# A change to a kernel

A Trainium2 kernel in Tile for eight cores. Each change is traced through the code before it is run; then its result is given, and at the end why.

## The inputs

From the reference program:

~~~python
D_MODEL = 1024
BATCH = 1
SEQ = 1024
DEPTH = 2
HEAD_DIM = 64
BLOCK = 128
WINDOW = 128
GRID_W = 64
A_HEADS = 6
A_KV_HEADS = 2
B_HEADS = 6
B_KV_HEADS = 2
C_HEADS = 6
C_V_DIM = 2 * HEAD_DIM
X_HEADS = 4
MEM_LEN = 256
REL_HEADS = 6
REL_BUCKETS = 32
REL_MAX_DIST = 128
ROPE_THETA = 10000.0
EPS = 1e-6
NEG_INF = -1e30
N_EVEN = (DEPTH + 1) // 2
N_ODD = DEPTH // 2
EVEN_MIX = (A_HEADS + B_HEADS + X_HEADS) * HEAD_DIM
ODD_MIX = C_HEADS * C_V_DIM + X_HEADS * HEAD_DIM
EVEN_SPLITS = (A_HEADS * HEAD_DIM, A_KV_HEADS * HEAD_DIM, A_KV_HEADS * HEAD_DIM,
               B_HEADS * HEAD_DIM, B_KV_HEADS * HEAD_DIM, B_KV_HEADS * HEAD_DIM,
               X_HEADS * HEAD_DIM, EVEN_MIX)
ODD_SPLITS = (C_HEADS * HEAD_DIM, C_HEADS * HEAD_DIM, C_HEADS * HEAD_DIM, C_HEADS * HEAD_DIM,
              C_HEADS * C_V_DIM, X_HEADS * HEAD_DIM, ODD_MIX)
EVEN_IN = sum(EVEN_SPLITS)
ODD_IN = sum(ODD_SPLITS)
kernel_name = "hybrid_window_axial_diff_encoder"
def setup_float32(seed: int = 0) -> dict:
    key = jax.random.key(0)
    ks = jax.random.split(key, 21)
    f32 = jnp.float32
    nrm = lambda k, shape, s: jax.random.normal(k, shape, f32) * s
    gain = lambda k, shape: 1.0 + 0.02 * jax.random.normal(k, shape, f32)
    dinv = D_MODEL ** -0.5
    return {
        "x": nrm(ks[0], (BATCH, SEQ, D_MODEL), 1.0),
        "mem": nrm(ks[1], (BATCH, MEM_LEN, D_MODEL), 1.0),
        "rel_bias": nrm(ks[2], (REL_BUCKETS, REL_HEADS), 0.5),
        "mem_norm": gain(ks[3], (D_MODEL,)),
        "final_norm": gain(ks[4], (D_MODEL,)),
        "even_norm": gain(ks[5], (N_EVEN, D_MODEL)),
        "even_w_in": nrm(ks[6], (N_EVEN, D_MODEL, EVEN_IN), dinv),
        "even_sink": nrm(ks[7], (N_EVEN, A_HEADS), 1.0),
        "even_q_norm": gain(ks[8], (N_EVEN, HEAD_DIM)),
        "even_k_norm": gain(ks[9], (N_EVEN, HEAD_DIM)),
        "even_w_mem_kv": nrm(ks[10], (N_EVEN, D_MODEL, 2 * X_HEADS * HEAD_DIM), dinv),
        "even_w_out": nrm(ks[11], (N_EVEN, EVEN_MIX, D_MODEL), EVEN_MIX ** -0.5),
        "odd_norm": gain(ks[12], (N_ODD, D_MODEL)),
        "odd_w_in": nrm(ks[13], (N_ODD, D_MODEL, ODD_IN), dinv),
        "odd_lambda_q1": nrm(ks[14], (N_ODD, HEAD_DIM), 0.1),
        "odd_lambda_k1": nrm(ks[15], (N_ODD, HEAD_DIM), 0.1),
        "odd_lambda_q2": nrm(ks[16], (N_ODD, HEAD_DIM), 0.1),
        "odd_lambda_k2": nrm(ks[17], (N_ODD, HEAD_DIM), 0.1),
        "odd_subln": gain(ks[18], (N_ODD, C_V_DIM)),
        "odd_w_mem_kv": nrm(ks[19], (N_ODD, D_MODEL, 2 * X_HEADS * HEAD_DIM), dinv),
        "odd_w_out": nrm(ks[20], (N_ODD, ODD_MIX, D_MODEL), ODD_MIX ** -0.5),
    }
def setup_float32(seed=0):
    import zlib
    import numpy as np
    out = dict(_drawn_inputs(seed))
    spreads = {}
    factors = {'mem_norm': 8.0,
     'final_norm': 23.778,
     'even_norm': 8.0,
     'even_sink': 8.0,
     'even_q_norm': 8.0,
     'even_k_norm': 8.0,
     'odd_norm': 4.071,
     'odd_lambda_q1': 200.0,
     'odd_subln': 200.0}
    for name, (base, spread) in spreads.items():
        noise = np.random.default_rng([zlib.crc32(name.encode()), seed]).standard_normal(out[name].shape)
        drawn = base * np.exp(spread * noise) if base else spread * noise
        out[name] = __import__('jax').numpy.asarray(drawn.astype(out[name].dtype))
    for name, factor in factors.items():
        out[name] = (out[name] * factor).astype(out[name].dtype)
    return out
def setup_inputs():
    return {k: jnp.asarray(v).astype(jnp.bfloat16) for k, v in setup_float32(0).items()}
~~~

## The kernel

This version passes the check below. Parts that the changes do not touch are left out, as marked.

~~~python
import math
from contextlib import ExitStack
import ml_dtypes
import numpy as np
import concourse.bass as bass
from concourse import mybir
from concourse.libnrt import PhysicalAddress, get_dma_mask_from_physical, logical_to_physical_core_id
F32 = mybir.dt.float32
BF16 = mybir.dt.bfloat16
F16 = mybir.dt.float16
ALU = mybir.AluOpType
ACTF = mybir.ActivationFunctionType
AX = mybir.AxisListType
PSUM = bass.MemoryType.PSUM
DRAM = bass.MemoryType.DRAM
NEG = -1e30
EPS = 1e-6
GROUPS = [list(range(8))]
LAM_INIT = 0.8 - 0.6 * math.exp(-0.3)
LINE = 2560
WL = 1664
def input_shard_spec():
    c8 = ("core_a", "core_b", "hbm")
    return {
        "x": (None, c8, None),
        "even_w_mem_kv": (None, None, c8),
        "odd_w_mem_kv": (None, None, c8),
    }
def _bucket(rel):
    n = np.abs(rel)
    nf = np.maximum(n, 1).astype(np.float32)
    large = 8 + (
        np.log(nf / np.float32(8)) / np.float32(math.log(16.0)) * np.float32(8)
    ).astype(np.int32)
    large = np.minimum(large, 15)
    return np.where(rel > 0, 16, 0) + np.where(n < 8, n, large)
def _onehot():
    m = np.zeros((33, LINE), np.float32)
    for x in range(2048):
        m[int(_bucket(np.array(1023 - x))), x] = 1.0
    for x in range(2048, 2560):
        rel = 255 - (x - 2048)
        row = int(_bucket(np.array(rel))) if abs(rel) <= 128 else 32
        m[row, x] = 1.0
    return m.astype(ml_dtypes.bfloat16)
# ... lines 46 to 55 left out
def chip_of(arm):
    rank = arm.logical % 8
    return rank, [
        PhysicalAddress.from_phys(logical_to_physical_core_id(arm.logical - rank + q, 0)) for q in range(8)
    ]
def kernel(tc, ins, outs):
    nc = tc.nc
    ET = mybir.EngineType
    with tc.manual_schedule(engines={ET.PE, ET.Activation, ET.DVE, ET.Pool, ET.SP}):
        _body(tc, nc, ins, outs[0])
def _body(tc, nc, ins, out):
    V, S, T, G = nc.vector, nc.scalar, nc.tensor, nc.gpsimd
    P = 128
# ... lines 69 to 76 left out
    with ExitStack() as es:
        cp = es.enter_context(tc.tile_pool(name="cp", bufs=1))
        wp = es.enter_context(tc.tile_pool(name="wp", bufs=2))
        ps_s = es.enter_context(tc.tile_pool(name="ps_s", bufs=2, space=PSUM))
        ps_t = es.enter_context(tc.tile_pool(name="ps_t", bufs=2, space=PSUM))
        ps_o = es.enter_context(tc.tile_pool(name="ps_o", bufs=2, space=PSUM))
        dp = es.enter_context(tc.tile_pool(name="dp", bufs=1, space=DRAM))
        def ctile(shape, dt, name, tag=None):
            return cp.tile(shape, dt, name=name, tag=tag or name)
        def s_tile(shape=(128, 1024)):
            return ps_s.tile(list(shape), F32, name="s", tag="s")
        def t_tile(shape, dt):
            return ps_t.tile(list(shape), dt, name="t", tag="t")
        def o_tile(n=512):
            return ps_o.tile([128, n], F32, name="o", tag="o")
        ld = nc.sync.dma_start
        win = ctile([128, 2, 384], F16, "win", "m5")
        ev = ctile([128, 8, 384], F16, "ev", "eva")
# ... lines 95 to 105 left out
        w0kv = ctile([128, 8, 512], BF16, "w0kv", "t8")
        w0q = ctile([128, 8, 1024], BF16, "w0q", "wq")
        w0g = ctile([128, 8, 1024], BF16, "w0g", "wg")
        mb = ctile([128, 2, 1024], BF16, "mb", "m3")
        wm = ctile([128, 8, 128], BF16, "wm")
        w0d = ins["even_w_in"][0, :, :].rearrange("(k p) c -> p k c", p=128)
        w1d = ins["odd_w_in"][0, :, :].rearrange("(k p) c -> p k c", p=128)
        def ldw(dst, o, src, a, b, step):
            for k in range(0, 8, step):
                ld(out=dst[:, k:k + step, o:o + b - a], in_=src[:, k:k + step, a:b])
        def send(cc, sem, dst, src):
            inc = cc.remote_dma_broadcast_einops(dst, src, remote_sem=sem, repeat="R p f -> S p R f")
            cc.wait_inc(sem, inc, acquire=[dst])
        ld(out=xb[:], in_=ins["x"][0, :, :])
        V.memset(tab[:], NEG)
        warm = ctile([128, 512], F16, "warm", "q32")
        V.memset(warm[:], 0.0)
        S.dma_start(out=idb[:], in_=idb_d[:, :])
        S.dma_start(out=gn[0:8, :], in_=ins["even_norm"][0, :].rearrange("(k p) -> k p", p=128))
        S.dma_start(out=tab[0:32, :], in_=ins["rel_bias"][:, :])
        mhalf = ctile([128, 16], F32, "mhalf")
        G.memset(mhalf[:], -0.5)
        G.dma_start(out=gn[8:16, :], in_=ins["mem_norm"][:].rearrange("(k p) -> k p", p=128))
        G.dma_start(out=idh[:], in_=id_d[:, :])
        G.dma_start(out=gqk[:, 0, :], in_=ins["even_q_norm"][0:1, :].to_broadcast([128, 64]))
        G.dma_start(out=gqk[:, 1, :], in_=ins["even_k_norm"][0:1, :].to_broadcast([128, 64]))
        G.memset(win[:], 0.0)
        ones = ctile([128, 128], F16, "ones")
        G.memset(ones[:], 1.0)
        es0 = es.enter_context(ExitStack())
        cc0 = es0.enter_context(
            tc.collective(replica_groups=GROUPS, shared_outs=[win[:], ev[:], evm[:]], sems=3)
        )
        ld(out=oh[:, 1152:WL], in_=oh_d[:, 2048:LINE])
        ldw(w0kv, 0, w0d, 384, 640, 4)
        pid_s = nc.sync.partition_id()
        ld(out=rope[:].rearrange("p a b -> p (a b)"), in_=rope_d[bass.ds(pid_s * 128, 128), :])
        ldw(w0q, 0, w0d, 0, 384, 4)
        wps = o_tile()
        def warm_pe(n, new=False):
            w = o_tile() if new else wps
            for _ in range(n):
                T.matmul(w[:], ones[:] if new else warm[:, 0:128], wo0[:, 0, 0:512] if new else warm[:], start=True, stop=True)
        def pow_mhalf(dst, src, w):
            G.tensor_tensor(dst, src, mhalf[:, 0:w], op=ALU.pow)
        def rsqrt_mean(dst, ss, n, w):
            V.tensor_scalar(dst, ss, 1.0 / n, EPS, op0=ALU.mult, op1=ALU.add)
            pow_mhalf(dst, dst, w)
        def sumsq(src, dst):
            junk = wp.tile([128, 1024], F16, name="junk", tag="e", bufs=4)
            S.activation(junk[:], src, ACTF.Square, accum_out=dst)
        def copy_out(eng, dst, src):
            if eng is S:
                S.activation(dst, src, ACTF.Copy)
            else:
                eng.tensor_copy(dst, src)
        warm_pe(4)
# ... lines 163 to 165 left out
        sumsq(xb[:], ssx[:, 0:1])
        gT = ctile([128, 16], F32, "gT")
        tp = t_tile([128, 8, 128], BF16)
        for k in range(8):
            T.transpose(tp[:, k, :], xb[:, k * 128:(k + 1) * 128], idb[:])
        gp = t_tile([128, 16], BF16)
        T.transpose(gp[:], gn[:], idb[0:16, 0:16])
        V.tensor_copy(gT[:], gp[:])
        hi0 = ctile([128, 8, 128], F16, "hi0", "n1")
        lo0 = ctile([128, 8, 128], F16, "lo0", "n2")
        xT = ctile([128, 8, 128], BF16, "xT", "yT")
        V.tensor_copy(xT[:], tp[:])
        V.tensor_scalar(rx[:, 0:1], ssx[:, 0:1], 1.0 / 1024, EPS, op0=ALU.mult, op1=ALU.add)
        pow_mhalf(rx[:, 0:1], rx[:, 0:1], 1)
        for k in range(8):
            if k % 3 == 2:
                G.tensor_scalar(hi0[:, k, :], xT[:, k, :], gT[:, k:k + 1], None, op0=ALU.mult)
            else:
                S.activation(hi0[:, k, :], xT[:, k, :], ACTF.Copy, scale=gT[:, k:k + 1])
        biasA = ctile([128, 6, 384], BF16, "biasA", "m6")
        line_sb = ctile([6, WL], BF16, "line_sb", "m2")
        line_d = dp.tile([6, 1152], BF16, name="line_d")
        lineA_d = dp.tile([6, 512], BF16, name="lineA_d")
        def bias_line(a, b, n):
            lp = o_tile()
            T.matmul(lp[0:6, 0:b - a], tab[:], oh[:, a:b], start=True, stop=True)
            copy_out(V if n else S, line_sb[:, a:b], lp[0:6, 0:b - a])
            warm_pe(n)
        bias_line(1152, WL, 3)
        ld(out=lineA_d[:], in_=line_sb[:, 1152:WL])
        ldw(w0kv, 256, w0d, 1024, 1280, 4)
        ldw(w0q, 384, w0d, 640, 1024, 4)
        for k in range(8):
            V.scalar_tensor_tensor(
                lo0[:, k, :], xT[:, k, :], gT[:, k:k + 1], hi0[:, k, :], op0=ALU.mult, op1=ALU.subtract
            )
        V.tensor_scalar(rx8[:, 0:1], rx[:, 0:1], 0.125, None, op0=ALU.mult)
# ... lines 203 to 212 left out
        paym = ctile([128, 384], F16, "paym")
        def proj_hi(ps, w, a, b, klo):
            for k in range(8):
                T.matmul(ps[:, 0:b - a], hi0[:, k, :], w[:, k, a:b], start=(k == 0), stop=(k == 7 and klo == 0))
        def proj_lo(ps, w, a, klo):
            for k in range(8):
                T.matmul(ps[:, 0:klo], lo0[:, k, :], w[:, k, a:a + klo], start=False, stop=(k == 7))
        def rope_combine(dst, t1, t2):
            d = dst.rearrange("p h (s t q) -> p (h s) t q", s=2, t=2)
            a = t1.rearrange("p h (s t q) -> p (h s) t q", s=2, t=2)
            b = t2.rearrange("p h (s t q) -> p (h s) t q", s=2, t=2)
            V.tensor_tensor(d[:, :, 0, :], a[:, :, 0, :], b[:, :, 1, :], op=ALU.subtract)
            V.tensor_tensor(d[:, :, 1, :], b[:, :, 0, :], a[:, :, 1, :], op=ALU.add)
# ... lines 226 to 232 left out
        def k_T(a, dst):
            tk = t_tile([128, 2, 128], F16)
            for i in range(2):
                T.transpose(tk[:, i, :], kst[:, a + i, :, :].rearrange("p a b -> p (a b)"), idh[:])
            V.tensor_copy(dst, tk[:].rearrange("p a b -> p (a b)"))
        qT = ctile([128, 16, 2, 128], F16, "qT", "t8")
        def q_split(src, nh):
            qs = wp.tile([128, 6, 2, 2, 64], F16, name="qs", tag="qs", bufs=2)
            V.tensor_copy(qs[:, 0:nh, 0, 0, :], src)
            V.tensor_tensor(qs[:, 0:nh, 1, 0, :], src, qs[:, 0:nh, 0, 0, :], op=ALU.subtract)
            G.tensor_copy(qs[:, 0:nh, 0, 1, :], qs[:, 0:nh, 0, 0, :])
            G.tensor_copy(qs[:, 0:nh, 1, 1, :], qs[:, 0:nh, 1, 0, :])
            return qs
        def q_T(qs, a, n, h0, eng):
            tq = t_tile([128, n, 2, 128], F16)
            for j in range(n):
                for hl in range(2):
                    T.transpose(tq[:, j, hl, :], qs[:, a + j, hl, :, :].rearrange("p a b -> p (a b)"), idh[:])
            copy_out(eng, qT[:, h0:h0 + n, :, :], tq[:])
        mw = ctile([128, 2, 8, 256], BF16, "mw", "t12")
        mT = mw[:, 0, :, :]
        wmg = mw[:, 1, :, :].rearrange("p k (a c) -> p a k c", a=2)
        tms = [None, None]
        def mem_T(kk):
            tms[kk] = t_tile([128, 4, 256], BF16)
            for k in range(4):
                for t in range(2):
                    c = (kk * 4 + k) * 128
                    T.transpose(tms[kk][:, k, t * 128:(t + 1) * 128], mb[:, t, c:c + 128], idb[:])
        def mem_copy(kk, eng):
            copy_out(eng, mT[:, kk * 4:kk * 4 + 4, :], tms[kk][:])
        nsink = ctile([128, 6], F32, "nsink")
        y0 = ctile([128, 1024], F16, "y0", "n3")
        def exp_rows(dst, src, nm, l, scale=1.0):
            S.activation(dst, src, ACTF.Exp, bias=nm, scale=scale, accum_out=l)
        def e_tile():
            return wp.tile([128, 1024], F16, name="e", tag="e", bufs=4)
        def et_tile():
            return wp.tile([128, 8, 128], F16, name="et", tag="et", bufs=3)
        def probs_T(e, nt, eng):
            tt = t_tile([128, 8, 128], F16)
            for t in range(nt):
                T.transpose(tt[:, t, :], e[:, t * 128:(t + 1) * 128], idh[:])
            et = et_tile()
            copy_out(eng, et[:, 0:nt, :], tt[:, 0:nt, :])
            return et
        def run_units(units, lag_t, lag_pv, after=()):
# ... lines 280 to 293 left out
        def nothing(st=None):
            return st
        def scale_gate(yt, o, r, sg, yc, nh, eng=G):
            n = nh * 64
            tmp = wp.tile([128, 6, 64], F32, name="ftmp", tag="ftmp", bufs=1)
            V.tensor_tensor(
                tmp[:, 0:nh, :], o[:, 0:n].rearrange("p (h c) -> p h c", h=nh),
                r.unsqueeze(2).to_broadcast([128, nh, 64]), op=ALU.mult,
            )
            eng.tensor_tensor(
                yt[:, yc:yc + n], tmp[:, 0:nh, :].rearrange("p h c -> p (h c)"), sg[:, yc:yc + n], op=ALU.mult
            )
        def gate_unit(hT, wf, rhalf, sg):
            x = [None] * 3
            def s(j):
                if j == 0:
                    x[0] = s_tile()
                for k in range(8):
                    T.matmul(
                        x[0][:, j * 512:(j + 1) * 512], hT[:, k, :], wf()[:, k, j * 512:j * 512 + 512],
                        start=(k == 0), stop=(k == 7),
                    )
            def act():
                x[1] = wp.tile([128, 1024], F32, name="th", tag="big", bufs=2)
                S.activation(x[1][:], x[0][:], ACTF.Tanh, scale=rhalf)
                x[2] = wp.tile([128, 1024], F32, name="zr", tag="big", bufs=2)
                S.activation(x[2][:], x[0][:], ACTF.Copy, scale=rhalf)
            def stt():
                V.scalar_tensor_tensor(sg[:], x[1][:], 1.0, x[2][:], op0=ALU.add, op1=ALU.mult)
            return s, act, stt
        def cross_unit(qTf, mkTf, mvf, sg, yt, k=None):
            lx = wp.tile([128, 4], F32, name="xl", tag="xl")
            def s():
                xs = s_tile((128, 4, 256)) if k is None else None
                xs = [xs[:, 0:2, :], xs[:, 2:4, :]] if k is None else [t_tile([128, 2, 256], F32) for _ in range(2)]
                mx = wp.tile([128, 4], F32, name="xmx", tag="xmx")
                for h in range(4):
                    terms = qTf(h)
                    for i, lh in enumerate(terms):
                        T.matmul(
                            xs[h // 2][:, h % 2, :], lh, mkTf(h), start=(i == 0), stop=(i == len(terms) - 1)
                        )
                for j in range(2):
                    V.tensor_reduce(mx[:, 2 * j:2 * j + 2], xs[j][:], axis=AX.X, op=ALU.max, negate=True)
                return xs, mx
            def ex(x):
                xs, mx = x
                e = e_tile()
                for h in range(4):
                    exp_rows(e[:, h * 256:(h + 1) * 256], xs[h // 2][:, h % 2, :], mx[:, h:h + 1], lx[:, h:h + 1])
                return e
            def t(e):
                return probs_T(e, 8, V)
            def pv(et):
                o = o_tile()
                for h in range(4):
                    for t in range(2):
                        T.matmul(
                            o[:, h * 64:h * 64 + 64], et[:, h * 2 + t, :], mvf(h, t), start=(t == 0), stop=(t == 1)
                        )
                V.reciprocal(lx[:], lx[:])
                if k is not None:
                    V.tensor_scalar(lx[:], lx[:], k, None, op0=ALU.mult)
                scale_gate(yt, o, lx[:], sg, 768, 4, V if k is None else G)
            return s, ex, t, pv
        sg0 = ctile([128, 1024], F32, "sg0", "m4")
        nmA = ctile([128, 6], F32, "nmA")
        lA = ctile([128, 6], F32, "lA")
        seA = ctile([128, 6], F32, "seA")
        oA = [None]
        def a_unit(hp):
            a = hp * 2
            def s():
                sp = s_tile((128, 2, 512))
                for j in range(2):
                    h = a + j
                    kv = h // 3
                    sj = sp[:, j, 0:384].rearrange("p (b c) -> p b c", b=3)
                    c = kv * 128
                    for hl in range(2):
# ... lines 374 to 380 left out
                sa = wp.tile([128, 2, 384], F32, name="sa", tag="big", bufs=2)
                for j in range(2):
                    h = a + j
                    V.tensor_tensor_reduce(
                        sa[:, j, :], sp[:, j, 0:384], biasA[:, h, ::-1], -1.0, 3e38, ALU.add, ALU.min, nmA[:, h:h + 1]
                    )
                V.tensor_tensor(nmA[:, a:a + 2], nmA[:, a:a + 2], nsink[:, a:a + 2], op=ALU.min)
                return sa
            def ex(sa):
                e = e_tile()
                for j in range(2):
                    h = a + j
                    exp_rows(e[:, j * 384:(j + 1) * 384], sa[:, j, :], nmA[:, h:h + 1], lA[:, h:h + 1], scale=-1.0)
                return e
            def t(e):
                return probs_T(e, 6, V)
            def pv(et):
                if hp == 0:
                    oA[0] = o_tile()
                o = oA[0]
                for j in range(2):
                    h = a + j
                    kv = h // 3
                    c = 256 + kv * 64
                    for t, v in enumerate((win[:, 0, :], payA[:], win[:, 1, :])):
                        T.matmul(
                            o[:, h * 64:h * 64 + 64], et[:, j * 3 + t, :], v[:, c:c + 64],
                            start=(t == 0), stop=(t == 2),
                        )
            return s, ex, t, pv
        nmB = ctile([128, 6], F32, "nmB")
        lB = ctile([128, 6], F32, "lB")
        oB = [None] * 3
        def b_unit(h):
            kv = h // 3
            def s():
                sp = s_tile()
                for j in range(2):
                    for hl in range(2):
                        T.matmul(
                            sp[:, j * 512:(j + 1) * 512], qT[:, 6 + h, hl, :],
                            ev[:, 4 * j:4 + 4 * j, kv * 128:128 + kv * 128],
                            start=(hl == 0), stop=(hl == 1),
                        )
                V.tensor_reduce(nmB[:, h:h + 1], sp[:], axis=AX.X, op=ALU.max, negate=True)
                return sp
            def ex(sp):
                e = e_tile()
                exp_rows(e[:], sp[:], nmB[:, h:h + 1], lB[:, h:h + 1])
                return e
            def t(e):
                return probs_T(e, 8, S if h in (1, 3) else V)
            def pv(et):
                p = h // 2
                if h % 2 == 0:
                    oB[p] = o_tile()
                o = oB[p]
                for t in range(8):
                    T.matmul(
                        o[:, (h % 2) * 64:(h % 2) * 64 + 64], et[:, t, :], ev[:, t, 256 + kv * 64:320 + kv * 64],
                        start=(t == 0), stop=(t == 7),
                    )
                if h % 2:
                    V.reciprocal(lB[:, h - 1:h + 1], lB[:, h - 1:h + 1])
                    if p < 2:
                        scale_gate(y0, o, lB[:, h - 1:h + 1], sg0, 384 + p * 128, 2)
                    else:
                        for q in range(2):
                            c = 640 + q * 64
                            V.scalar_tensor_tensor(
                                y0[:, c:c + 64], o[:, q * 64:q * 64 + 64], lB[:, 4 + q:5 + q], sg0[:, c:c + 64],
                                op0=ALU.mult, op1=ALU.mult,
                            )
            return s, ex, t, pv
        qT1 = ctile([128, 16, 128], F16, "qT1", "m6")
        mkT0 = ctile([128, 4, 256], F16, "mkT0", "wm")
        mkT1 = ctile([128, 2, 256], F16, "mkT1", "kt")
        mk1n = ctile([128, 2, 4, 64], F16, "mk1n", "kst")
        mv1 = ctile([128, 4, 128], F16, "mv1", "xq32")
        def mem_keys():
            G.tensor_copy(
                mk1n[:].rearrange("p t h c -> p h t c"),
                evm[:, 0:4, 256:384].rearrange("p h (t c) -> p h t c", t=2),
            )
            G.tensor_copy(mv1[:], evm[:, 4:8, 256:384])
            G.memset(qT1[:], 0.0)
            tmk = t_tile([128, 4, 256], F16)
            for h in range(4):
                for t in range(2):
                    T.transpose(tmk[:, h, t * 128:(t + 1) * 128], evm[:, h, t * 128:t * 128 + 128], idh[:])
            V.tensor_copy(mkT0[:], tmk[:])
        def mem_keys1():
            tmk1 = t_tile([128, 2, 256], F16)
            for pr in range(2):
                for t in range(2):
                    T.transpose(
                        tmk1[:, pr, t * 128:(t + 1) * 128],
                        mk1n[:, t, 2 * pr:2 * pr + 2, :].rearrange("p a b -> p (a b)"), idh[:],
                    )
            S.activation(mkT1[:], tmk1[:], ACTF.Copy)
        ys = [y0, None]
        yT0 = ctile([128, 8, 128], F16, "yT0", "yT")
        yTs = [yT0, None]
        def chunk_T(i, a, b, eng):
            dt, ident = (F16, idh) if i == 0 else (BF16, idb)
            ty = t_tile([128, b - a, 128], dt)
            for k in range(a, b):
                T.transpose(ty[:, k - a, :], ys[i][:, k * 128:(k + 1) * 128], ident[:])
            copy_out(eng, yTs[i][:, a:b, :], ty[:])
        pps = [None, None]
        x1h = ctile([128, 1024], F16, "x1h", "xb")
        def out_mm(i, wo, ks, js=(0, 1), start=False, stop=False):
            for j in js:
                if start:
                    pps[j] = s_tile((128, 512))
                    T.matmul(
                        pps[j][:], (idb, idh)[i][:], (xb, x1h)[i][:, j * 512:(j + 1) * 512], start=True, stop=False
                    )
                for k in ks:
                    T.matmul(
                        pps[j][:], yTs[i][:, k, :], wo[:, k, j * 512:(j + 1) * 512],
                        start=False, stop=(stop and k == ks[-1]),
                    )
        xu0 = cross_unit(
            lambda h: [qT[:, 12 + h, 0, :], qT[:, 12 + h, 1, :]],
            lambda h: mkT0[:, h, :],
            lambda h, t: evm[:, 4 + h, t * 128:t * 128 + 64],
            sg0, y0,
        )
        au = [a_unit(h) for h in range(3)]
# ... lines 511 to 536 left out
        ld(out=biasA[:], in_=bass.AP(lA_ap.tensor, lA_ap.offset, [[1, 128], [512, 6], [1, 384]]))
        ld(out=vtt[:], in_=vt_d[bass.ds(pid_s, 1), :].to_broadcast([128, 2]))
        ld(out=sink[:], in_=ins["even_sink"][0:1, :].to_broadcast([128, 6]))
# ... lines 540 to 542 left out
        ld(out=oh[:, 0:1152], in_=oh_d[:, bass.ds(pid_s * 128, 1152)])
        ldw(w0g, 0, w0d, 1536, 2560, 1)
        ld(out=wm[:, :, 0:64], in_=ins["even_w_mem_kv"][0, :, :].rearrange("(k p) c -> p k c", p=128))
        ld(out=wm[:, :, 64:128], in_=ins["odd_w_mem_kv"][0, :, :].rearrange("(k p) c -> p k c", p=128))
        wo0 = ctile([128, 8, 1024], BF16, "wo0", "wo")
        wo0d = ins["even_w_out"][0, :, :].rearrange("(k p) c -> p k c", p=128)
        ldw(wo0, 0, wo0d, 0, 1024, 1)
        w1kv = [ctile([128, 8, 384], BF16, f"w1kv{i}", f"evo{i}") for i in range(4)]
# ... lines 551 to 556 left out
        proj_lo(kb, w0kv, 256, 128)
        S.activation(bk32[:], kb[:, 0:128], ACTF.Copy, scale=rx[:, 0:1])
        ksq = wp.tile([128, 1024], F32, name="ksq", tag="big", bufs=2)
        for h in range(2):
            S.activation(ksq[:, h * 64:h * 64 + 64], bk32[:, h, :], ACTF.Square, accum_out=ssk[:, h:h + 1])
        S.activation(payB[:, 256:384], kb[:, 128:256], ACTF.Copy, scale=rx[:, 0:1])
        q_T(qsA, 0, 3, 0, S)
        q_T(qsA, 3, 3, 3, V)
        for cs in range(2):
            V.tensor_tensor(
                kt[:, cs, :, :], bk32[:], rt[:, 1, cs:cs + 1, :].to_broadcast([128, 2, 64]), op=ALU.mult
            )
        rope_combine(rk32[:], kt[:, 0, :, :], kt[:, 1, :, :])
        rsqrt_mean(rsk[:], ssk[:], 64, 2)
        V.tensor_scalar(biasA[:, :, 256:384], biasA[:, :, 256:384], vtt[:, 0:1], None, op0=ALU.add)
        V.tensor_scalar(biasA[:, :, 0:128], biasA[:, :, 0:128], vtt[:, 1:2], None, op0=ALU.add)
        V.tensor_scalar(nsink[:], sink[:], -1.0, None, op0=ALU.mult)
        qb = o_tile()
# ... lines 575 to 581 left out
        for t in range(2):
            sumsq(mb[:, t, :], ssx[:, 1 + t:2 + t])
        ea0 = au[0][0]()
        proj_lo(qb, w0q, 384, 384)
        k_T(2, payB[:, 0:256])
        send(cc0, cc0.sems[1], ev[:], payB[:])
        mem_T(0)
        V.tensor_scalar(bq32[:], qb[:, 0:384], rx[:, 0:1], None, op0=ALU.mult)
        ea0 = au[0][1](ea0)
        mem_copy(0, S)
        ssq = ctile([128, 6], F32, "ssq")
# ... lines 593 to 596 left out
        bqr = ctile([128, 6, 64], F32, "bqr", "q32")
        G.tensor_tensor(t2[:], bq32[:], rt[:, 0, 1:2, :].to_broadcast([128, 6, 64]), op=ALU.mult)
        V.tensor_tensor(sqj[:], bq32[:], bq32[:], op=ALU.mult)
        V.tensor_reduce(ssq[:], sqj[:], axis=AX.X, op=ALU.add)
        rsqrt_mean(rsq[:], ssq[:], 64, 6)
        xp = s_tile((128, 512))
        proj_hi(xp, w0q, 768, 1024, 256)
        mem_T(1)
        proj_lo(xp, w0q, 768, 256)
        xq32 = ctile([128, 4, 64], F32, "xq32")
        S.activation(xq32[:], xp[:, 0:256], ACTF.Copy, scale=rx8[:, 0:1])
        V.tensor_tensor(t1[:], bq32[:], rt[:, 0, 0:1, :].to_broadcast([128, 6, 64]), op=ALU.mult)
        ea1 = au[1][0]()
        bias_line(0, 512, 0)
        bias_line(512, 1024, 0)
        bias_line(1024, 1152, 0)
        rope_combine(bqr[:], t1[:], t2[:])
        ea1 = au[1][1](ea1)
        mem_copy(1, S)
        def wm_hi(a, b):
            for k in range(a, b):
                G.tensor_scalar(wmg[:, 0, k, :], wm[:, k, :], gT[:, 8 + k:9 + k], None, op0=ALU.mult)
        def wm_lo_g(a, b):
            tmp = ctile([128, 128], F32, "wm_t", "sqj")
            for k in range(a, b):
                G.tensor_scalar(tmp[:], wm[:, k, :], gT[:, 8 + k:9 + k], None, op0=ALU.mult)
                G.tensor_tensor(wmg[:, 1, k, :], tmp[:], wmg[:, 0, k, :], op=ALU.subtract)
        def wm_lo(a, b):
            for k in range(a, b):
                V.scalar_tensor_tensor(
                    wmg[:, 1, k, :], wm[:, k, :], gT[:, 8 + k:9 + k], wmg[:, 0, k, :],
                    op0=ALU.mult, op1=ALU.subtract,
                )
        V.tensor_tensor(bqr[:], bqr[:], rsq[:].unsqueeze(2).to_broadcast([128, 6, 64]), op=ALU.mult)
        qsB = q_split(bqr[:], 6)
        wm_hi(0, 8)
        ta0 = au[0][2](ea0)
        gu = gate_unit(hi0, lambda: w0g, rx8[:, 1:2], sg0)
        gu[0](0)
        ea2 = au[2][0]()
        ta1 = au[1][2](ea1)
        gu[0](1)
        ea2 = au[2][1](ea2)
        gu[1]()
        V.tensor_tensor(seA[:], nmA[:], nsink[:], op=ALU.subtract)
        S.activation(seA[:], seA[:], ACTF.Exp)
        q_T(qsB, 0, 3, 6, V)
        q_T(qsB, 3, 3, 9, S)
        qsX = q_split(xq32[:], 4)
        rsqrt_mean(rx[:, 1:3], ssx[:, 1:3], 1024, 2)
        wm_lo_g(5, 8)
        bu = [b_unit(h) for h in range(6)]
        un = [*bu, xu0]
        st = [None] * 7
        def sm(i):
            st[i] = un[i][0]()
        def ex(i):
            st[i] = un[i][1](st[i])
        def tr(i):
            st[i] = un[i][2](st[i])
        def pv(i):
            un[i][3](st[i])
        ld(out=line_d[:], in_=line_sb[:, 0:1152])
        for i in range(4):
            ldw(w1kv[i], 0, w1d, 768 + 384 * i, 1152 + 384 * i, 4)
        g1 = ctile([128, 1024], BF16, "g1", "gx")
        ld(out=g1[:], in_=ins["odd_norm"][0:1, :].to_broadcast([128, 1024]))
        lv = ctile([128, 4, 64], BF16, "lv")
        for i, n in enumerate(("odd_lambda_q1", "odd_lambda_k1", "odd_lambda_q2", "odd_lambda_k2")):
            ld(out=lv[:, i, :], in_=ins[n][0:1, :].to_broadcast([128, 64]))
        sub = ctile([128, 128], BF16, "sub")
        ld(out=sub[:], in_=ins["odd_subln"][0:1, :].to_broadcast([128, 128]))
        w1q = ctile([128, 8, 1024], BF16, "w1q", "wq")
        ldw(w1q, 0, w1d, 0, 768, 2)
        ldw(w1q, 768, w1d, 2304, 2560, 4)
        sm(0)
        ex(0)
        wm_lo(0, 5)
        V.tensor_tensor(lA[:], lA[:], seA[:], op=ALU.add)
        V.reciprocal(lA[:], lA[:])
        sm(1)
        ta2 = au[2][2](ea2)
        au[0][3](ta0)
        au[1][3](ta1)
        q_T(qsX, 0, 4, 12, S)
        ex(1)
        tr(0)
        gu[2]()
        sm(2)
        au[2][3](ta2)
        scale_gate(y0, oA[0], lA[:], sg0, 0, 6)
        m32 = ctile([128, 2, 128], F32, "m32")
        mp = o_tile(256)
        for t in range(2):
            for hl in range(2):
                for k in range(8):
                    T.matmul(
                        mp[:, t * 128:(t + 1) * 128], mT[:, k, t * 128:(t + 1) * 128], wmg[:, hl, k, :],
                        start=(hl == 0 and k == 0), stop=(hl == 1 and k == 7),
                    )
        for t in range(2):
            S.activation(m32[:, t, :], mp[:, t * 128:(t + 1) * 128], ACTF.Copy, scale=rx[:, 1 + t:2 + t])
        pm0 = paym[:, 0:256].rearrange("p (t a c) -> p t a c", t=2, a=2)
        V.tensor_copy(pm0[:, :, 0, :], m32[:, :, 0:64])
        V.tensor_tensor(pm0[:, :, 1, :], m32[:, :, 0:64], pm0[:, :, 0, :], op=ALU.subtract)
        V.tensor_copy(paym[:, 256:384].rearrange("p (t c) -> p t c", t=2), m32[:, :, 64:128])
        send(cc0, cc0.sems[2], evm[:], paym[:])
        es0.close()
        biasN = ctile([128, 6, 1024], BF16, "biasN", "t12")
        la = line_d[:]
        for h in range(6):
            ld(
                out=biasN[:, h, :],
                in_=bass.AP(la.tensor, la.offset + h * 1152, [[1, 128], [1, 1024]]),
            )
        w1g = ctile([128, 8, 1024], BF16, "w1g", "wg")
        ldw(w1g, 0, w1d, 2560, 3584, 1)
        ex(2)
        tr(1)
        pv(0)
        sm(3)
        ex(3)
        tr(2)
        pv(1)
        lprod = ctile([128, 2, 64], F32, "lprod")
        lsum = ctile([128, 2], F32, "lsum")
        lexp = ctile([128, 2], F32, "lexp")
        lam = ctile([128, 6], F32, "lam")
        lmi = ctile([128, 1], mybir.dt.int32, "lmi")
        diag1 = ctile([128, 128], F16, "diag1")
        gsub = ctile([128, 128], F32, "gsub")
        def lam_a():
            for i in range(2):
                V.tensor_tensor(lprod[:, i, :], lv[:, 2 * i, :], lv[:, 2 * i + 1, :], op=ALU.mult)
            V.tensor_reduce(lsum[:], lprod[:], axis=AX.X, op=ALU.add)
            S.activation(lexp[:], lsum[:], ACTF.Exp)
        def lam_b():
            V.scalar_tensor_tensor(lam[:, 0:1], lexp[:, 0:1], LAM_INIT, lexp[:, 1:2], op0=ALU.add, op1=ALU.subtract)
            V.scalar_tensor_tensor(lam[:, 1:2], lam[:, 0:1], -1.0, lam[:, 0:1], op0=ALU.mult, op1=ALU.max)
            V.tensor_scalar(lam[:, 1:2], lam[:, 1:2], 1.0, None, op0=ALU.max)
            V.tensor_scalar(
                lmi[:], lam[:, 1:2].bitcast(mybir.dt.int32), 0x7F800000, None, op0=ALU.bitwise_and
            )
            V.reciprocal(lam[:, 1:2], lmi[:].bitcast(F32))
            V.scalar_tensor_tensor(lam[:, 2:3], lam[:, 0:1], -1.0, lam[:, 1:2], op0=ALU.mult, op1=ALU.mult)
            V.scalar_tensor_tensor(lam[:, 3:4], lam[:, 1:2], EPS, lam[:, 1:2], op0=ALU.mult, op1=ALU.mult)
            V.tensor_scalar(diag1[:], idh[:], lam[:, 1:2], None, op0=ALU.mult)
            V.tensor_scalar(gsub[:], sub[:], 1.0 - LAM_INIT, None, op0=ALU.mult)
        sm(4)
        chunk_T(0, 0, 3, S)
        ex(4)
        tr(3)
        pv(2)
        sm(5)
        ex(5)
        mem_keys()
        tr(4)
        pv(3)
        chunk_T(0, 3, 4, S)
        sm(6)
        tr(5)
        lam_a()
        ex(6)
        pv(4)
        out_mm(0, wo0, [0, 1, 2, 3], js=(0,), start=True)
        pv(5)
        chunk_T(0, 4, 6, S)
        tr(6)
        lam_b()
        out_mm(0, wo0, [4, 5], js=(0,))
        out_mm(0, wo0, [0, 1, 2, 3, 4, 5], js=(1,), start=True)
        pv(6)
        chunk_T(0, 6, 8, S)
        out_mm(0, wo0, [6, 7], stop=True)
        mem_keys1()
        warm_pe(6, True)
        pay1k = ctile([128, 768], F16, "pay1k", "t1")
        pay1v = ctile([128, 768], F16, "pay1v", "m2")
        ev1k = ctile([128, 2, 8, 384], F16, "ev1k", "eva")
        ev1v = ctile([128, 8, 768], F16, "ev1v", "evb")
        es1 = es.enter_context(ExitStack())
        cc1 = es1.enter_context(tc.collective(replica_groups=GROUPS, shared_outs=[ev1k[:], ev1v[:]], sems=3))
        h1 = ctile([128, 1024], F16, "h1", "n2")
        hT1 = ctile([128, 8, 128], F16, "hT1", "n1")
        ss1 = ctile([128, 4], F32, "ss1")
        r1 = ctile([128, 4], F32, "r1")
        ms1 = ctile([128, 2], F32, "ms1")
        rd = ctile([128, 2, 128], F16, "rd")
        rbc = ctile([128, 128], F32, "rbc")
        def half(t, j):
            return t[:, j * 512:(j + 1) * 512]
        def sq(i, j):
            junk = wp.tile([128, 1024], F16, name="junk", tag="e", bufs=4)
            S.activation(junk[:, 0:512], pps[j][:], ACTF.Square, accum_out=ss1[:, 2 * i + j:2 * i + j + 1])
        def x_rsqrt(i):
            V.tensor_tensor(ss1[:, 2 * i:2 * i + 1], ss1[:, 2 * i:2 * i + 1], ss1[:, 2 * i + 1:2 * i + 2], op=ALU.add)
            V.tensor_scalar(ms1[:, i:i + 1], ss1[:, 2 * i:2 * i + 1], 1.0 / 1024, EPS, op0=ALU.mult, op1=ALU.add)
            pow_mhalf(r1[:, 2 * i:2 * i + 1], ms1[:, i:i + 1], 1)
        for j in range(2):
            sq(0, j)
            V.tensor_tensor(half(h1, j), pps[j][:], half(g1, j), op=ALU.mult)
        for j in range(2):
            th1 = t_tile([128, 4, 128], F16)
            for k in range(4):
                T.transpose(th1[:, k, :], h1[:, (4 * j + k) * 128:(4 * j + k + 1) * 128], idh[:])
            copy_out(S if j else V, hT1[:, 4 * j:4 * j + 4, :], th1[:])
        x_rsqrt(0)
        G.tensor_scalar(lam[:, 4:5], ms1[:, 0:1], 4.0 / 128, None, op0=ALU.mult)
# ... lines 805 to 808 left out
        def proj1_T(ps, w, o, blocks):
            for i in blocks:
                for k in range(8):
                    T.matmul(
                        ps[:, i * 128:(i + 1) * 128], w[:, k, o + i * 128:o + (i + 1) * 128], hT1[:, k, :],
                        start=(k == 0), stop=(k == 7),
                    )
        kp = [o_tile() for _ in range(2)]
        proj1_T(kp[0], w1kv[0], 0, range(3))
        rps = t_tile([128, 128], F32)
        for i in range(2):
            T.matmul(rps[:], ones[:], rd[:, i, :], start=(i == 0), stop=(i == 1))
        S.activation(rbc[:], rps[:], ACTF.Copy)
        def k_send(j):
            V.tensor_tensor(
                pay1k[:, j * 384:(j + 1) * 384].rearrange("p (a b) -> p a b", a=3),
                kp[j][:, 0:384].rearrange("p (a b) -> p a b", a=3),
                rbc[:].unsqueeze(1).to_broadcast([128, 3, 128]), op=ALU.mult,
            )
            send(cc1, cc1.sems[j], ev1k[:, j], pay1k[:, j * 384:(j + 1) * 384])
        k_send(0)
        copy_out(S, half(x1h, 0), pps[0][:])
        copy_out(S, half(x1h, 1), pps[1][:])
        proj1_T(kp[1], w1kv[1], 0, range(3))
        k_send(1)
        qd = qT1[:].rearrange("p (a b) q -> p a b q", b=2)
# ... lines 835 to 844 left out
        def v_proj(j):
            vp = o_tile()
            for k in range(8):
                T.matmul(
                    vp[:, 0:384], hT1[:, k, :], w1kv[2 + j][:, k, :], start=(k == 0), stop=(k == 7),
                )
            return vp
        def v_out(j, vp):
            S.activation(pay1v[:, j * 384:(j + 1) * 384], vp[:, 0:384], ACTF.Copy, scale=r1[:, 0:1])
# ... lines 854 to 858 left out
        def gate_half(j):
            gps = o_tile()
            for k in range(8):
                T.matmul(gps[:], hT1[:, k, :], w1g[:, k, j * 512:(j + 1) * 512], start=(k == 0), stop=(k == 7))
            return gps
        def gate_th(j, gps):
            S.activation(half(th1, j), gps[:], ACTF.Tanh, scale=r1[:, 1:2])
        def gate_stt(j, gps):
            V.scalar_tensor_tensor(half(sg1, j), half(th1, j), 1.0, gps[:], op0=ALU.add, op1=ALU.mult)
            a, n = (0, 4) if j == 0 else (512, 2)
            s3 = sg1[:, a:a + n * 128].rearrange("p (h e) -> p h e", h=n)
            G.tensor_tensor(s3, s3, gsub[:].unsqueeze(1).to_broadcast([128, n, 128]), op=ALU.mult)
# ... lines 871 to 886 left out
        def c_unit(h):
            def s(i):
# ... lines 889 to 898 left out
                else:
                    sb = wp.tile([128, 1024], F32, name="sb", tag="big", bufs=2)
# ... lines 901 to 903 left out
                return eC[:, h % 4 * 2 + i, :] if h % 4 < 2 else e_tile()[:], sb, j12
            def ex(x):
                e, sb, j12 = x
                exp_rows(e, sb[:], nmC[:, j12:j12 + 1], lC[:, j12:j12 + 1], scale=-1.0)
            def diag(es_):
                l1, l2 = lC[:, h:h + 1], lC[:, 6 + h:7 + h]
                V.tensor_tensor(ll[:, h:h + 1], l1, lam[:, 2:3], op=ALU.mult)
                V.reciprocal(cC[:, h:h + 1], l2)
                d2 = wp.tile([128, 128], F16, name="d2", tag="d2")
                V.tensor_scalar(d2[:], idh[:], cC[:, h:h + 1], ll[:, h:h + 1], op0=ALU.mult, op1=ALU.mult)
                G.tensor_tensor(elC[:, h:h + 1], l1, l1, op=ALU.mult)
                G.tensor_scalar(elC[:, h:h + 1], elC[:, h:h + 1], lam[:, 5:6], None, op0=ALU.mult)
                return d2
            def t_half(es_, d2, et, half):
                tt = t_tile([128, 4, 128], F32)
                for t in range(4):
                    c = (half * 4 + t) * 128
                    T.matmul(tt[:, t, :], es_[0][0][:, c:c + 128], diag1[:], start=True, stop=False)
                    T.matmul(tt[:, t, :], es_[1][0][:, c:c + 128], d2[:], start=False, stop=True)
                copy_out(S if half == 0 else V, et[:, half * 4:half * 4 + 4, :], tt[:])
            def pv(et):
                oC[h] = o_tile(128)
                o = oC[h][:]
                for t in range(8):
                    T.matmul(
                        o, et[:, t, :], ev1v[:, t, h * 128:(h + 1) * 128], start=(t == 0), stop=(t == 7)
                    )
                sqj1 = wp.tile([128, 128], F16, name="sqj1", tag="sqj1")
                S.activation(sqj1[:], o, ACTF.Square, accum_out=ssC[:, h:h + 1])
            def gated():
                oc[h] = wp.tile([128, 128], F32, name="oc", tag="oc", bufs=3)
                V.tensor_tensor(oc[h][:], oC[h][:], sg1[:, h * 128:(h + 1) * 128], op=ALU.mult)
            def fin():
                rv = rvC[:, h:h + 1]
                G.tensor_scalar(rv, ssC[:, h:h + 1], lam[:, 4:5], elC[:, h:h + 1], op0=ALU.mult, op1=ALU.add)
                pow_mhalf(rv, rv, 1)
            def fin_y():
                c = h * 128
                E = G if h < 3 else V
                E.tensor_scalar(y1[:, c:c + 128], oc[h][:], rvC[:, h:h + 1], None, op0=ALU.mult)
# ... lines 944 to 948 left out
        def cs(h, i):
            es_[h] = (es_[h] or []) + [cu[h][0](i)]
        def ce(h, i):
            cu[h][1](es_[h][i])
        def ct(h, j):
            if j == 0:
                ets[h] = et_tile()
            cu[h][3](es_[h], d2s[h], ets[h], j)
        def cd(h):
            d2s[h] = cu[h][2](es_[h])
        def cpv(h):
            cu[h][4](ets[h])
        def cg(h):
            cu[h][7]()
        def cy(h):
            cu[h][6]()
        q_proj(6, 8, t_tile([128, 256], F32))
# ... lines 966 to 980 left out
        send(cc1, cc1.sems[2], ev1v[:], pay1v[:])
        gf = ctile([128, 1024], BF16, "gf", "gx")
        ld(out=gf[:], in_=ins["final_norm"][:].unsqueeze(0).to_broadcast([128, 1024]))
        wo1 = ctile([128, 8, 1024], BF16, "wo1", "wo")
        S.activation(wo1[0:1, 0, 0:8], pay1v[0:1, 384:392], ACTF.Copy)
        wo1d = ins["odd_w_out"][0, :, :].rearrange("(k p) c -> p k c", p=128)
        ldw(wo1, 0, wo1d, 0, 1024, 1)
        ce(1, 1)
        cd(0)
# ... lines 990 to 1020 left out
        ce(5, 0)
        cy(0)
        cpv(1)
        cg(1)
# ... lines 1025 to 1027 left out
        ct(3, 1)
        ce(5, 1)
        cy(1)
        g1_ = gate_half(1)
        cd(5)
        cpv(2)
        cg(2)
        cu[2][5]()
        evo = ctile([128, 8, 1024], BF16, "evo", "wg")
        es2 = es.enter_context(ExitStack())
        pieces = [0, 16, 48, 80, 112, 128]
        cc2 = es2.enter_context(tc.collective(replica_groups=GROUPS, shared_outs=[evo[:]], sems=5))
        ct(4, 0)
        ct(4, 1)
        gate_th(1, g1_)
        gate_stt(1, g1_)
        ct(5, 0)
        cy(2)
        cpv(3)
        cg(3)
        cu[3][5]()
        ct(5, 1)
        xu1[3](xt)
        chunk_T(1, 0, 3, S)
        cpv(4)
        out_mm(1, wo1, [0, 1], start=True)
        cg(4)
        cu[4][5]()
        cy(3)
        cpv(5)
        cg(5)
        cu[5][5]()
        chunk_T(1, 3, 4, S)
        chunk_T(1, 6, 8, S)
        out_mm(1, wo1, [2, 3, 6, 7])
        cy(4)
        chunk_T(1, 4, 5, S)
        cy(5)
        chunk_T(1, 5, 6, V)
        for j in range(2):
            out_mm(1, wo1, [4, 5], js=(j,), stop=True)
        xg = ctile([128, 512], F32, "xg", "m3")
        fo = ctile([128, 1024], BF16, "fo", "n1")
        sq(1, 0)
        sq(1, 1)
        x_rsqrt(1)
        V.tensor_tensor(xg[:], pps[1][:], half(gf, 1), op=ALU.mult)
        V.scalar_tensor_tensor(half(fo, 0), pps[0][:], r1[:, 2:3], half(gf, 0), op0=ALU.mult, op1=ALU.mult)
        S.activation(half(fo, 1), xg[:], ACTF.Copy, scale=r1[:, 2:3])
        for arm in tc.SwitchCoreId([mybir.EngineType.Pool, mybir.EngineType.SP], n=128):
            rank, chip = chip_of(arm)
            masks = [get_dma_mask_from_physical(p.phys, chip[0].phys) for p in chip]
            if rank:
                for i in range(5):
                    a, b = pieces[i:i + 2]
# ... lines 1083 to 1085 left out
                    )
            else:
                ld(out=out[0, 0:128, :], in_=fo[:])
                cc2.wait_entry_barrier(synchronizes=[evo[:]])
                o4 = out[0, 128:1024, :].rearrange("(r p) f -> p r f", p=128)
                for i in range(5):
                    a, b = pieces[i:i + 2]
                    cc2.wait_inc(cc2.sems[i], sum(m.bit_count() for m in masks[1:]), acquire=[evo[a:b]])
                    ld(out=o4[a:b], in_=evo[a:b, 1:8, :])
        es2.close()
~~~

## The check

Each version is built for the chip and then run in the instruction-level simulator with its race detector on. The run must end, and the outputs must be finite and agree with the reference within bounds. A version can fail by a data race, a semaphore race, a deadlock, NaN or inf, wrong values, a read of memory that it has not written, or a refusal by the build. The simulator fills memory that was never written with NaN and refuses most reads of bytes that still belong to an earlier tile. Tile gives a tile its slot at its first write; tiles of one tag take their slots in the order in which the code first writes them, while other ready work may be reordered; a deadlock over slots is found when the kernel is built.

## Change 1, to the kernel above

~~~diff
--- before.py
+++ after.py
@@ -132,6 +132,8 @@
         G.memset(win[:], 0.0)
         ones = ctile([128, 128], F16, "ones")
         G.memset(ones[:], 1.0)
+        zero = ctile([128, 1], F32, "zero")
+        G.memset(zero[:], 0.0)
         es0 = es.enter_context(ExitStack())
         cc0 = es0.enter_context(
             tc.collective(replica_groups=GROUPS, shared_outs=[win[:], ev[:], evm[:]], sems=3)
@@ -422,11 +424,14 @@
                             ev[:, 4 * j:4 + 4 * j, kv * 128:128 + kv * 128],
                             start=(hl == 0), stop=(hl == 1),
                         )
-                V.tensor_reduce(nmB[:, h:h + 1], sp[:], axis=AX.X, op=ALU.max, negate=True)
-                return sp
-            def ex(sp):
+                sb = wp.tile([128, 1024], F32, name="sb", tag="big", bufs=2)
+                V.tensor_tensor_reduce(
+                    sb[:], sp[:], zero[:].to_broadcast([128, 1024]), -1.0, 3e38, ALU.add, ALU.min, nmB[:, h:h + 1]
+                )
+                return sb
+            def ex(sb):
                 e = e_tile()
-                exp_rows(e[:], sp[:], nmB[:, h:h + 1], lB[:, h:h + 1])
+                exp_rows(e[:], sb[:], nmB[:, h:h + 1], lB[:, h:h + 1], scale=-1.0)
                 return e
             def t(e):
                 return probs_T(e, 8, S if h in (1, 3) else V)
@@ -615,7 +620,10 @@
         mem_copy(1, S)
         def wm_hi(a, b):
             for k in range(a, b):
-                G.tensor_scalar(wmg[:, 0, k, :], wm[:, k, :], gT[:, 8 + k:9 + k], None, op0=ALU.mult)
+                if k < 4:
+                    S.activation(wmg[:, 0, k, :], wm[:, k, :], ACTF.Copy, scale=gT[:, 8 + k:9 + k])
+                else:
+                    G.tensor_scalar(wmg[:, 0, k, :], wm[:, k, :], gT[:, 8 + k:9 + k], None, op0=ALU.mult)
         def wm_lo_g(a, b):
             tmp = ctile([128, 128], F32, "wm_t", "sqj")
             for k in range(a, b):
@@ -646,7 +654,7 @@
         rsqrt_mean(rx[:, 1:3], ssx[:, 1:3], 1024, 2)
         wm_lo_g(5, 8)
         bu = [b_unit(h) for h in range(6)]
-        un = [*bu, xu0]
+        un = [*bu[0:5], xu0, bu[5]]
         st = [None] * 7
         def sm(i):
             st[i] = un[i][0]()
@@ -657,34 +665,20 @@
         def pv(i):
             un[i][3](st[i])
         ld(out=line_d[:], in_=line_sb[:, 0:1152])
-        for i in range(4):
+        for i in range(3):
             ldw(w1kv[i], 0, w1d, 768 + 384 * i, 1152 + 384 * i, 4)
-        g1 = ctile([128, 1024], BF16, "g1", "gx")
-        ld(out=g1[:], in_=ins["odd_norm"][0:1, :].to_broadcast([128, 1024]))
-        lv = ctile([128, 4, 64], BF16, "lv")
-        for i, n in enumerate(("odd_lambda_q1", "odd_lambda_k1", "odd_lambda_q2", "odd_lambda_k2")):
-            ld(out=lv[:, i, :], in_=ins[n][0:1, :].to_broadcast([128, 64]))
-        sub = ctile([128, 128], BF16, "sub")
-        ld(out=sub[:], in_=ins["odd_subln"][0:1, :].to_broadcast([128, 128]))
-        w1q = ctile([128, 8, 1024], BF16, "w1q", "wq")
-        ldw(w1q, 0, w1d, 0, 768, 2)
-        ldw(w1q, 768, w1d, 2304, 2560, 4)
         sm(0)
+        wm_lo(0, 5)
         ex(0)
-        wm_lo(0, 5)
-        V.tensor_tensor(lA[:], lA[:], seA[:], op=ALU.add)
-        V.reciprocal(lA[:], lA[:])
         sm(1)
         ta2 = au[2][2](ea2)
         au[0][3](ta0)
         au[1][3](ta1)
+        ex(1)
+        au[2][3](ta2)
+        sm(2)
         q_T(qsX, 0, 4, 12, S)
-        ex(1)
         tr(0)
-        gu[2]()
-        sm(2)
-        au[2][3](ta2)
-        scale_gate(y0, oA[0], lA[:], sg0, 0, 6)
         m32 = ctile([128, 2, 128], F32, "m32")
         mp = o_tile(256)
         for t in range(2):
@@ -701,6 +695,18 @@
         V.tensor_tensor(pm0[:, :, 1, :], m32[:, :, 0:64], pm0[:, :, 0, :], op=ALU.subtract)
         V.tensor_copy(paym[:, 256:384].rearrange("p (t c) -> p t c", t=2), m32[:, :, 64:128])
         send(cc0, cc0.sems[2], evm[:], paym[:])
+        S.activation(w1kv[3][0:1, 0::4, 0:4], paym[0:1, 0:8].rearrange("p (a b) -> p a b", a=2), ACTF.Copy)
+        ldw(w1kv[3], 0, w1d, 1920, 2304, 4)
+        g1 = ctile([128, 1024], BF16, "g1", "gx")
+        ld(out=g1[:], in_=ins["odd_norm"][0:1, :].to_broadcast([128, 1024]))
+        lv = ctile([128, 4, 64], BF16, "lv")
+        for i, n in enumerate(("odd_lambda_q1", "odd_lambda_k1", "odd_lambda_q2", "odd_lambda_k2")):
+            ld(out=lv[:, i, :], in_=ins[n][0:1, :].to_broadcast([128, 64]))
+        sub = ctile([128, 128], BF16, "sub")
+        ld(out=sub[:], in_=ins["odd_subln"][0:1, :].to_broadcast([128, 128]))
+        w1q = ctile([128, 8, 1024], BF16, "w1q", "wq")
+        ldw(w1q, 0, w1d, 0, 768, 2)
+        ldw(w1q, 768, w1d, 2304, 2560, 4)
         es0.close()
         biasN = ctile([128, 6, 1024], BF16, "biasN", "t12")
         la = line_d[:]
@@ -711,6 +717,10 @@
             )
         w1g = ctile([128, 8, 1024], BF16, "w1g", "wg")
         ldw(w1g, 0, w1d, 2560, 3584, 1)
+        V.tensor_tensor(lA[:], lA[:], seA[:], op=ALU.add)
+        V.reciprocal(lA[:], lA[:])
+        gu[2]()
+        scale_gate(y0, oA[0], lA[:], sg0, 0, 6)
         ex(2)
         tr(1)
         pv(0)
@@ -743,31 +753,32 @@
             V.tensor_scalar(diag1[:], idh[:], lam[:, 1:2], None, op0=ALU.mult)
             V.tensor_scalar(gsub[:], sub[:], 1.0 - LAM_INIT, None, op0=ALU.mult)
         sm(4)
-        chunk_T(0, 0, 3, S)
+        chunk_T(0, 0, 4, S)
         ex(4)
         tr(3)
         pv(2)
+        mem_keys()
         sm(5)
         ex(5)
-        mem_keys()
         tr(4)
         pv(3)
-        chunk_T(0, 3, 4, S)
         sm(6)
         tr(5)
-        lam_a()
         ex(6)
         pv(4)
+        lam_a()
+        chunk_T(0, 4, 5, S)
         out_mm(0, wo0, [0, 1, 2, 3], js=(0,), start=True)
         pv(5)
-        chunk_T(0, 4, 6, S)
         tr(6)
         lam_b()
-        out_mm(0, wo0, [4, 5], js=(0,))
-        out_mm(0, wo0, [0, 1, 2, 3, 4, 5], js=(1,), start=True)
+        out_mm(0, wo0, [4], js=(0,))
+        out_mm(0, wo0, [0, 1, 2, 3, 4], js=(1,), start=True)
         pv(6)
         chunk_T(0, 6, 8, S)
-        out_mm(0, wo0, [6, 7], stop=True)
+        out_mm(0, wo0, [6, 7])
+        chunk_T(0, 5, 6, V)
+        out_mm(0, wo0, [5], stop=True)
         mem_keys1()
         warm_pe(6, True)
         pay1k = ctile([128, 768], F16, "pay1k", "t1")
@@ -1040,9 +1051,9 @@
         ct(4, 0)
         ct(4, 1)
         gate_th(1, g1_)
+        cy(2)
         gate_stt(1, g1_)
         ct(5, 0)
-        cy(2)
         cpv(3)
         cg(3)
         cu[3][5]()
@@ -1059,11 +1070,14 @@
         cu[5][5]()
         chunk_T(1, 3, 4, S)
         chunk_T(1, 6, 8, S)
-        out_mm(1, wo1, [2, 3, 6, 7])
+        out_mm(1, wo1, [2])
+        out_mm(1, wo1, [3])
         cy(4)
         chunk_T(1, 4, 5, S)
+        out_mm(1, wo1, [6])
         cy(5)
         chunk_T(1, 5, 6, V)
+        out_mm(1, wo1, [7])
         for j in range(2):
             out_mm(1, wo1, [4, 5], js=(j,), stop=True)
         xg = ctile([128, 512], F32, "xg", "m3")
~~~

### Trace

1. Hunks in order.
- `zero`, a [128,1] F32 constant in pool `cp`, set by `G.memset`.
- `b_unit`: the max reduction becomes a `tensor_tensor_reduce` into `sb`, pool `wp`, tag `"big"`, `bufs=2`; `ex` reads `sb` with scale -1.
- `wm_hi`: k = 0..3 move from GpSimd to ScalarE.
- `un` becomes b0..b4, `xu0`, b5.
- `w1kv[3]`, `g1`, `lv`, `sub` and `w1q` loads move after the `send` on `cc0.sems[2]`, and `wm_lo(0, 5)` moves before `ex(0)`.
- `lA`, `gu[2]()` and the first `scale_gate` move to after the `w1g` load.
- A one-partition ScalarE write into `w1kv[3]` precedes its load.
- `mem_keys`, `lam_a`, `chunk_T(0, ...)` and `out_mm(0, ...)` are reordered.
- Late: `cy(2)` precedes `gate_stt`, and `out_mm(1, ...)` is split.

2. `zero`. Is it written before its first read? `G.memset(zero[:], 0.0)` stands long before `sm(0)`, and Tile tracks the dependency. The VectorE instruction takes `sp` from PSUM and `zero` from SBUF, so it has only one PSUM tensor input, within the PSUM page's limit. `sb` is F32 in SBUF. The operands are legal.

3. Arithmetic of `b_unit`. The same form in `a_unit` gives `sa = -(s + bias)` and the minimum of it in `nmA`. Here `sb = -(s + 0)` and `nmB = min(-s) = -max(s)`. `exp_rows(..., scale=-1.0)` computes exp(s - max), the same as before. The values agree.

4. Slots of `"big"`. Its printed users are `ksq`, `sa` (a_unit), `th` and `zr` (gate_unit), and `sb`, with two slots. Who holds them when `sm(0)` first writes `sb`?
- `ea0`, `ea1` and `ea2` each write one `sa`. Each is read by its `ex`: `au[0][1]`, `au[1][1]` and `au[2][1]`, the last being `ea2 = au[2][1](ea2)`, directly before `gu[1]()`.
- `gu[1]()` then runs `act`: ScalarE writes `x[1]` (`th`) and `x[2]` (`zr`), both tag `"big"`. With the `sa` tiles released, these two fill slots 0 and 1.
- Their only reader is `stt`: `V.scalar_tensor_tensor(sg[:], x[1][:], 1.0, x[2][:], ...)`, called by `gu[2]()`.

5. Where is `gu[2]()` now? The old text called it after `tr(0)`, and between `gu[1]` and `gu[2]` the old `sm(0)` and `sm(1)` took no `"big"` tile, since `tensor_reduce` wrote only `nmB`. The new text calls it after the `w1g` load, behind `sm(0)`, `sm(1)` and `sm(2)`.
- First trip, `sm(0)`: the VectorE reduce writes `sb0`, a third live tile for two slots. It needs `th` released, so it needs `stt`.
- `stt` is a VectorE instruction later in the code than `sb0`'s write.
- Middle trip, `sm(1)`: `sb1` needs the slot of `zr`, with the same reader.
- Last trip before `gu[2]`, `sm(2)`: `sb2` would need `sb0` back, which `ex(0)` reads; that is never reached.

VectorE would therefore wait at `sb0` for an instruction behind it in its own stream.

6. Can another order of VectorE close this? `stt` needs only `th` and `zr`, so a scheduler free to lift it above `sm(0)` would free both slots. The body is written under `tc.manual_schedule(engines={ET.PE, ET.Activation, ET.DVE, ET.Pool, ET.SP})`, which names DVE, and its finely placed calls make sense only if order within an engine is kept. The code points to written order. The Trainium skill's VectorE queue is strict FIFO (TensorE page), so once emitted in that order nothing on the chip rescues it. The cycle is: `sb0` write, slot of `th`, `stt`, VectorE order, `sb0` write.

7. `wm_hi` on ScalarE. `wm` is BF16, `gT[:, 8 + k]` is a [128,1] pointer scale, and the output is `wmg` BF16 in SBUF. Readers `wm_lo_g` and `wm_lo` follow in the text and are tracked. It closes at once.

8. PSUM tag `"o"`, two slots. `oA[0]` is now live until the late `scale_gate`. `mp = o_tile(256)` takes the other slot and is read by two ScalarE copies. The next `o_tile` is in `pv(0)`, printed after `scale_gate`. Later, `pv(4)` opens `oB[2]`, `pv(5)` (`xu0`) takes the second slot, and `pv(6)` (b5) reuses `oB[2]`. Two are live at most, so the count holds.

9. PSUM tag `"s"`, two slots of two banks. Scores are now freed by VectorE's reduce, apart from `xu0`, whose `ex(5)` reads them. `pps[0]` and `pps[1]` come after `sm(6)` and `ex(5)`. No cycle shows.

10. The new unit order. `mem_keys()` now precedes `sm(5)`, so `mkT0` is written before `xu0` reads it. `chunk_T(0, 6, 8, S)` reads columns 768 to 1023, written by `pv(5)`. `chunk_T(0, 5, 6, V)` reads 640 to 767, written in `pv(6)`. `chunk_T(0, 4, 5, S)` reads 512 to 639, from `pv(3)`. The `ks` lists cover 0 to 7 for both j, and `stop` falls on k = 5 last. Values stand.

11. `w1kv[3][0:1, 0::4, 0:4]` selects k = 0 and 4, four columns each: 8 elements against `paym[0:1, 0:8]` as (2, 4). The shapes match, and the two loads overwrite those bytes after a tracked write-after-write dependency. `lv`, `sub` and `g1` are loaded before `lam_a`, `lam_b` and the `h1` product.

12. Late hunk. `cy(2)` reads `oc[2]` and `rvC`, written by `cg(2)` and `cu[2][5]()` earlier. `out_mm(1, wo1, [6])` and `[7]` follow `chunk_T(1, 6, 8, S)`. Sums only change order. Parts of c_unit are left out, and nothing is concluded from them.

13. Weighing. One fault is found: the third `"big"` tile at `sm(0)`, while both slots wait for `gu[2]()`, later on the same engine. It is met when the kernel is built, ahead of any run. The remaining doubt is whether the builder may lift `stt`. The forecast is a slot deadlock.

Verdict before the run: it deadlocks (chance of passing: 13 in 100).

### Result

The version deadlocked.

~~~text
concourse.bass_interp.DeadlockException: Deadlock detected!
Tile sb_976 (needed by I-977, InstCustomDveAnt from kernel.py::428) is waiting for a slot of tag 'big' of pool 'wp' (bufs=2); all of that tag's slots are held by th_928, zr_930.
If the tiles on a line above must be live at the same time, raise bufs= for their tag or give some of them another tag.
Core 0, ins I-978, InstTensorScalarPtr from kernel.py::634 deadlocked waiting for instruction I-977, InstCustomDveAnt from kernel.py::428 to start in instruction I-978
Core 0, ins I-979, InstTensorScalarPtr from kernel.py::634 deadlocked waiting for instruction I-978, InstTensorScalarPtr from kernel.py::634 to start in instruction I-979
Core 0, ins I-980, InstTensorScalarPtr from kernel.py::634 deadlocked waiting for instruction I-979, InstTensorScalarPtr from kernel.py::634 to start in instruction I-980
Core 0, ins I-984, InstActivation from kernel.py::269 deadlocked waiting for instruction I-977, InstCustomDveAnt from kernel.py::428 to complete in instruction I-984
Core 0, ins I-991, InstCustomDveAnt from kernel.py::428 deadlocked waiting for instruction I-977, InstCustomDveAnt from kernel.py::428 to start in instruction I-991
Core 0, ins I-991, InstCustomDveAnt from kernel.py::428 deadlocked waiting for instruction I-982, InstTensorScalarPtr from kernel.py::634 to start in instruction I-991
Core 0, ins I-1000, InstTensorCopy from kernel.py::163 deadlocked waiting for instruction I-991, InstCustomDveAnt from kernel.py::428 to start in instruction I-1000
Core 0, ins I-1015, InstActivation from kernels/tile_own_
~~~

## Trying a fix

Trace steps 4 to 6 found this fault: `sb_976`, needed by I-977 from line 428, waits for tag 'big' while `th_928` and `zr_930` hold both slots. Their reader `gu[2]()` must precede the first `sb` on VectorE; tag and bufs can stay. The message is cut.

~~~diff
--- before.py
+++ after.py
@@ -668,4 +668,5 @@
         for i in range(3):
             ldw(w1kv[i], 0, w1d, 768 + 384 * i, 1152 + 384 * i, 4)
+        gu[2]()
         sm(0)
         wm_lo(0, 5)
@@ -720,5 +721,4 @@
         V.tensor_tensor(lA[:], lA[:], seA[:], op=ALU.add)
         V.reciprocal(lA[:], lA[:])
-        gu[2]()
         scale_gate(y0, oA[0], lA[:], sg0, 0, 6)
         ex(2)
~~~

`stt` then waits only for `gu[1]()`, already ahead on ScalarE, and frees both slots before `sm(0)`. From there `sb2` reuses the slot that `ex(0)` frees, and each later `sb` of `b_unit` follows the `ex` two b units back. The new risk is `sg0` claiming tag `m4` earlier; a previous user, if any, is left out but likely finished. No space is added. A second fault hidden in the reordered loads or transposes remains possible, though the printed order shows none. Chance of passing: 85 in 100.

The patched version passed the check.

The run confirms that with `gu[2]()` ahead of `sm(0)` the slots suffice and the rest of the change passes; it was not run on a chip. The patch cures the fault. It gives up the late place of `gu[2]()`: VectorE's first `sb` write now stands behind both ScalarE writes of `act`. That an earlier user of `m4`, if any, was finished was a guess at left-out lines. No hunk was tested alone.

## Why change 1 failed

The deciding rule comes from the code (`bufs=2`, `tc.manual_schedule`) and the message: a pool tag has `bufs` slots, and the engine keeps the written order. Before the change `b_unit` took no `"big"` tile, since its `tensor_reduce` wrote only `nmB`. So `th` and `zr` could stay live past `sm(0)` and `sm(1)` until `gu[2]()`. Moving that call below `sm(2)` as well was not needed for the fault.

On a chip. The build stops while the instructions are being ordered, so no program exists and nothing reaches a chip.

The trace in hindsight. Steps 4, 5 and 6 decided it, and they hold. Step 6 rested partly on a guess, that `tc.manual_schedule` keeps the written order; the message settles it, since I-978, I-979 and I-980 each wait for their predecessor to start. The doubt whether `stt` might be lifted above `sm(0)` is settled the same way. Step 12 is wrong that the late hunk changes the order of sums: within each half `pps[j]` the terms still arrive as k = 2, 3, 6, 7, 4, 5, and only the interleaving of the two halves changes. Step 12 left `c_unit` open, and the failing version never reached a comparison of values; the patched version passed it. No second fault showed.

To carry over. When a change gives a unit a new tile under a shared tag, count the live tiles at each first write. If all slots are held, check that a reader that frees one does not itself wait for that write, whether by standing later on the same engine, as here, or through other engines.
